# A change to a kernel

A Trainium2 kernel in raw Bass. Each change is traced through the code before it is run; then its result is given, and at the end why.

## The inputs

From the reference program:

~~~python
D_MODEL = 1024
BATCH = 1
SEQ = 256
DEPTH = 1
D_CONV = D_MODEL // 2
CONV_WIDTH = 31
M_INNER = D_MODEL // 2
M_HEADS = 4
M_HEAD_DIM = M_INNER // M_HEADS
QK_CONV_WIDTH = 4
CHUNK = 64
N_GROUPS = 4
E_PER_GROUP = 8
N_EXPERTS = N_GROUPS * E_PER_GROUP
TOP_K = 2
D_EXPERT = D_MODEL // 2
EXPERT_ROWS = 128
RMS_EPS = 1e-6
LN_EPS = 1e-5
IN_WIDTHS = (D_CONV, D_CONV, M_INNER, M_INNER, M_INNER, M_INNER, M_HEADS, M_HEADS, D_MODEL, D_MODEL)
D_IN = 2 * D_CONV + 4 * M_INNER + 2 * M_HEADS + 2 * D_MODEL
DEPTH_2 = 2
N_MIXERS = 2
GRID_W = 64
Q_BLOCK = 128
EPS = 1e-6
A_HEAD_DIM = 64
A_N_HEADS = D_MODEL // (2 * A_HEAD_DIM)
A_ROT = A_HEAD_DIM // 4
ROPE_THETA_1D = 500000.0
B_HEAD_DIM = 128
B_N_HEADS = D_MODEL // B_HEAD_DIM
B_N_KV = max(1, B_N_HEADS // 4)
B_GROUP = B_N_HEADS // B_N_KV
ROPE_THETA_AXIAL = 10000.0
D_FF = -(-8 * D_MODEL // (3 * 256)) * 256
N_A_LAYERS = (DEPTH_2 + 1) // 2
N_B_LAYERS = DEPTH_2 // 2
_drawn_inputs = setup_inputs
def setup_inputs(seed=0):
    out = dict(first_inputs(seed))
    for name, value in second_inputs(seed + 1).items():
        if name != "x":
            out[name + "_2"] = value
    return out
def setup_inputs(seed=0):
    import zlib
    import numpy as np
    out = dict(_drawn_inputs(seed))
    spreads = {}
    factors = {'b_ada': 2.771,
     'g_norm1': 8.0,
     'conv_dw_b': 7.345,
     'conv_ln_g': 8.0,
     'conv_ln_b': 8.0,
     'qk_conv_b': 8.0,
     'm_norm_g': 8.0,
     'g_norm2': 4.695,
     'b_rg': 8.0,
     'b_re': 8.0,
     'g_final': 2.686,
     'ada_b_2': 3.516,
     'norm1_g_2': 8.0,
     'norm2_g_2': 7.205,
     'a_lam_k1_2': 3.836,
     'a_lam_q2_2': 64.0,
     'a_lam_k2_2': 200.0,
     'a_subln_g_2': 8.0,
     'b_qnorm_g_2': 8.0,
     'b_knorm_g_2': 8.0,
     'final_g_2': 7.167}
    for name, (base, spread) in spreads.items():
        noise = np.random.default_rng([zlib.crc32(name.encode()), seed]).standard_normal(out[name].shape)
        drawn = base * np.exp(spread * noise) if base else spread * noise
        out[name] = __import__('jax').numpy.asarray(drawn.astype(out[name].dtype))
    for name, factor in factors.items():
        out[name] = (out[name] * factor).astype(out[name].dtype)
    return out
~~~

## The kernel

This version passes the check below. Parts that the changes do not touch are left out, as marked.

~~~python
from contextlib import ExitStack
import concourse.bass as bass
from concourse import mybir
F32 = mybir.dt.float32
F32R = mybir.dt.float32r
I32 = mybir.dt.int32
ALU = mybir.AluOpType
ACT = mybir.ActivationFunctionType
AX = mybir.AxisListType
P = 128
S = 256
TT = S // P
D = 1024
KC = D // P
DC = D // 2
CC = DC // P
NH = 4
CONV_W = 31
QK_W = 4
NG, EPG = 4, 8
NE = NG * EPG
R = 64
MAIN = NE
FIRST = 2
SPILL = 8
NBLK = MAIN + SPILL
BODY = 4
RMS_EPS = 1e-6
LN_EPS = 1e-5
A_HEADS, A_HD, A_ROT = 8, 64, 16
B_HEADS, B_KV, B_HD = 8, 2, 128
D_FF = 2816
FJ = D_FF // (2 * P)
LAM_INIT = 0.2
NS = 6
SLOT = 4096
PHASE = 10372
BIG = 1e30
def stream_plan():
    pairs = [1, 1, 2, 2, 2, 2, 2, 2, 1, 1]
    assert FIRST + sum(pairs) == 18
    plan = {f"ada{m}": 2 * m for m in range(FIRST)}
    m, g = FIRST, 2 * FIRST
    for j in range(10):
        plan[f"w_in{j}"] = g
        g += 1
        for _ in range(pairs[j]):
            plan[f"ada{m}"] = g
            m += 1
            g += 2
    for name, n in (("conv_out", 1), ("m_out", 1), ("w_out", 2), ("moe", 3 * NBLK), ("a_qkv", 6), ("a_o", 2),
                    ("ffn0", 2 * FJ), ("b_qkv", 3), ("b_o", 2), ("ffn1", 2 * FJ)):
        plan[name] = g
        g += n
    plan["end"] = g
    return plan, pairs
def gemm_plan():
    out = []
    out = [("glu_a", 0, "dve"), ("glu_a", 1, "dve"), ("glu_b", 0, "act"), ("glu_b", 1, "act")]
    out += [(n, j, "act") for n in ("q", "k", "v", "o") for j in range(2)]
# ... lines 61 to 71 stand in the diff
    out += [("bq", j, "act") for j in range(4)] + [("bkv", j, "act") for j in range(2)]
    out += [("bo", j, "dve") for j in range(4)]
    return out
def build(nc, a, out):
    plan, pairs_after = stream_plan()
    gplan = gemm_plan()
    gindex = {(n, j): k for k, (n, j, _) in enumerate(gplan)}
    emptied = []
    seen = {"act": 0, "dve": 0}
    for _, _, who in gplan:
        seen[who] += 1
        emptied.append(seen[who])
    mod_dram = nc.dram_tensor("mod_rows", [3, 6, D], F32, kind="Internal").ap()
    with ExitStack() as ctx:
        def sb(name, shape, dt=F32):
            return ctx.enter_context(nc.sbuf_tensor(name, shape, dt))
        def sem(name):
            return ctx.enter_context(nc.semaphore(name))
        bank = [ctx.enter_context(nc.psum_tensor(f"bank{i}", [P, 512], F32)) for i in range(8)]
        acc = bank[0:4]
        tpb = bank[4:6]
        sc = bank[6:8]
        score_banks = (sc, acc[2:4])
        def sb_parts(*parts_):
            with ExitStack() as place:
                return [place.enter_context(nc.sbuf_tensor(name, shape, F32R)) for name, shape in parts_]
        ring_low, = sb_parts(("ring_low", [P, NS, SLOT]))
        ring = sb("ring", [P, NS, SLOT])
        x = sb("x", [P, TT, D])
        hhi, = sb_parts(("h_high", [P, KC, S]))
        h = sb("h", [P, TT, D])
        hlo, = sb_parts(("h_low", [P, KC, S]))
        hT = sb("hT", [P, KC, S])
        mod = sb("mod", [P, 6, D])
        gvec = sb("gvec", [P, D])
        arow = sb("arow", [P, 2, D])
        part = sb("part", [P, 2, 512])
        ident = sb("ident", [P, P])
        ones = sb("ones", [P, P])
        sel = sb("sel", [P, 1])
        before = sb("before", [P, P])
        cap = sb("cap", [P, S])
        iota = sb("iota", [P, 2, R])
        iota4 = sb("iota4", [P, NG])
        iota32 = sb("iota32", [P, NE])
        iotab = sb("iotab", [P, SPILL, NE])
        rows = hT[0:45, 0:2, :].rearrange("p a n -> p (a n)")
        rows2 = hT[0:17, 2, 0:P]
        BP = 32
        biases = arow[BP:BP + 18, 0, :]
        HP = 96
        grow = arow[HP:HP + NH, :, :].rearrange("p a n -> p (a n)")[:, 0:6 * S].rearrange("p (a n) -> p a n", n=S)
        headsel = arow[HP:HP + NH, 1, 2 * S:D].rearrange("p (a n) -> p a n", n=P)
        col = sb("col", [P, CC, 45])
        csb = sb("csb", [P, 16, 32])
        subcol = sb("subcol", [P, 1])
# ... lines 128 to 134 left out
        bif = bifs[HP:HP + NH, :]
        ovf = sb("ovf", [1, SPILL + 1], I32)
        whi, fhi, flo = sb_parts(("w_high_part", [P, 3, 2048]), ("f_high", [P, 3, 2, S]), ("f_low", [P, 3, 2, S]))
        phase = sb("phase", [P, PHASE])
# ... lines 139 to 151 left out
        upad = view(CC * UP, CC, UP)
        uacc = view(CC * S, CC, S)
        cacc = view(CC * S, CC, S)
        qpad = view(CC * QP, CC, QP)
        kpad = view(CC * QP, CC, QP)
        vm = view(TT * NH * (P + 1), TT, NH, P + 1)
# ... lines 158 to 162 left out
        rmcol = view(16, 2, TT, NH)
        emcol = view(8, TT, NH)
# ... lines 165 to 167 left out
        uT = phase[:, 0:CC * S].rearrange("p (a b) -> p a b", b=S)
        hmT = qpad[:, :, 0:S]
        sga = h
# ... lines 171 to 198 left out
        ksb = view(TT * D, TT, D)
        vsb = view(TT * D, TT, D)
# ... lines 201 to 228 left out
        pool_step, block_step, dve_step, act_step = (sem(n) for n in ("pool_step", "block_step", "dve_step", "act_step"))
# ... lines 230 to 234 left out
        g_free = {"act": sem("gemm_free_act"), "dve": sem("gemm_free_dve")}
# ... lines 236 to 238 left out
        u_ready, ud_ready, usq_ready, ln_sqrt, un_ready, ut_ready = (
# ... lines 240 to 262 left out
        def slot(g, c, n):
            return ring[:, g % NS, 0:c * n].rearrange("p (c n) -> p c n", n=n)
# ... lines 265 to 276 left out
        def wait_empty(pe, k):
            if k >= 4:
                who = gplan[k - 4][2]
                pe.wait_ge(g_free[who], emptied[k - 4])
# ... lines 281 to 283 left out
        def bank_of(name, j):
            return acc[gindex[(name, j)] % 4]
        def filled(eng, name, j):
            eng.wait_ge(g_full, gindex[(name, j)] + 1)
        def read(eng, name, j):
            k = gindex[(name, j)]
            eng.wait_ge(g_free[gplan[k][2]], emptied[k])
# ... lines 291 to 294 left out
        def unit(kind, g, ring=ring):
            if kind == 2:
                return ring[:, g % NS, 0:2 * D].rearrange("p (c n) -> p c n", n=D)
            w = ring[:, g % NS, :].rearrange("p (c u n) -> p c u n", u=2, n=2 * P)
            return w[:, :, :, kind * P:(kind + 1) * P]
        def high(kind):
            if kind == 2:
                return whi[:, 2, :].rearrange("p (c n) -> p c n", n=D)
# ... lines 303 to 316 left out
        def _(sp):
# ... lines 318 to 329 left out
            def ada(n):
                w = a["w_ada"][0] if n < 12 else a["ada_w_2"][(n - 12) // 12]
                g = plan[f"ada{n // 2}"] + n % 2
                load(slot(g, KC, 512), kxn(w)[:, :, (n % 12) * 512:(n % 12 + 1) * 512], g)
# ... lines 334 to 336 left out
            sp.dma_start(mod[:, 0:FIRST, :], a["b_ada"][0:1, 0:FIRST * D].rearrange("o (v d) -> o v d", v=FIRST)
                         .broadcast_to([P, FIRST, D])).then_inc(bias0_in, 16)
            sp.dma_start(gvec[:, :], a["g_norm1"].broadcast_to([P, D])).then_inc(g0_in, 16)
# ... lines 340 to 348 left out
            for z in range(2):
                sp.dma_start(bif[:, z:z + 1], a["b_if"][0, NH * z:NH * z + NH].rearrange("(h o) -> h o", o=1))\
                  .then_inc(small_in, 16)
            sp.dma_start(wif, kxn(a["w_in"][0])[:, :, 6 * DC:6 * DC + 8]).then_inc(small_in, 16)
            sp.dma_start(biases[0:6, :], a["b_ada"].rearrange("l (v d) -> (l v) d", d=D)).then_inc(bias_in, 16)
            sp.dma_start(biases[6:18, :], a["ada_b_2"].rearrange("l (v d) -> (l v) d", d=D)).then_inc(bias_in, 16)
            n = 2 * FIRST
            for j in range(10):
                g = plan[f"w_in{j}"]
                c0 = j * 512 if j < 6 else j * 512 + 8
                load(slot(g, KC, 512), kxn(a["w_in"][0])[:, :, c0:c0 + 512], g)
# ... lines 360 to 363 left out
            load(slot(g, 4, D), kxn(a["w_conv_out"][0]), g)
            g = plan["m_out"]
            load(slot(g, 4, D), kxn(a["w_m_out"][0]), g)
            for j in range(2):
                g = plan["w_out"] + j
                load(slot(g, KC, 512), kxn(a["w_out"][0])[:, :, j * 512:(j + 1) * 512], g)
# ... lines 370 to 372 left out
            def expert(e, g, i=None):
                for m, w in enumerate((gate, up, down)):
                    load(slot(g + m, *((KC, 512) if m < 2 else (4, D))),
# ... lines 376 to 391 left out
            for j in range(6):
                g = plan["a_qkv"] + j
                load(slot(g, KC, 512), kxn(a["a_w_qkv_2"][0])[:, :, j * 512:(j + 1) * 512], g)
            for j in range(2):
                g = plan["a_o"] + j
                load(slot(g, KC, 512), kxn(a["a_w_o_2"][0])[:, :, j * 512:(j + 1) * 512], g)
            def ffn(l):
                wi = a["f_w_in_2"][l].rearrange("(c p) (u n) -> p c u n", p=P, u=2)
                wo = a["f_w_out_2"][l].rearrange("(j m p) n -> j p m n", p=P, m=2)
# ... lines 401 to 405 left out
                def dn(j, g, i=None):
                    load(slot(g, 2, D), wo[bass.ds(j, 1)].rearrange("o p m n -> p (o m) n"), g, i, 6)
# ... lines 408 to 416 left out
            for j in range(3):
                g = plan["b_qkv"] + j
                load(slot(g, KC, 512), kxn(a["b_w_qkv_2"][0])[:, :, j * 512:(j + 1) * 512], g)
            for j in range(2):
                g = plan["b_o"] + j
                load(slot(g, KC, 512), kxn(a["b_w_o_2"][0])[:, :, j * 512:(j + 1) * 512], g)
            ffn(1)
        @block.gpsimd
        def _(pool):
# ... lines 426 to 429 left out
            def settle():
                pool.wait_ge(pool_step, steps[0])
            step(pool.memset(ident[:, :], 0.0))
            settle()
# ... lines 434 to 437 left out
            for q in range(4):
                settle()
                step(pool.memset(selall[32 * q:32 * q + 1, :], 1.0))
                step(pool.memset(sel[32 * q:32 * q + 1, :], 1.0))
            settle()
# ... lines 443 to 452 left out
            settle()
# ... lines 454 to 465 left out
            settle()
# ... lines 467 to 470 left out
            def load_mod(l, v):
                wait_stored(pool, 6 * l + v)
                pool.dma_start(mod[:, v, :], mod_dram[l, v:v + 1, :].broadcast_to([P, D])).then_inc(mod_in[v], 16)
# ... lines 474 to 476 left out
            def load_gain(n):
# ... lines 478 to 484 left out
                pool.dma_start(gain_at[n], gains[n].broadcast_to([P, D])).then_inc(g_in[n in (3, 5, 7)], 16)
            def root(n_out, src, tmp_, width, eps, done):
                step(pool.tensor_scalar(tmp_, src, 1.0 / width, eps, ALU.mult, ALU.add))
                settle()
                n = tmp_.shape[-1]
                pool.tensor_tensor(n_out, tmp_, half[:, 0:1].to_broadcast([P, n]), ALU.pow).then_inc(done, 1)
            def norm_root(n):
                pool.wait_ge(sq_done, TT * (n + 1))
                root(rstd[:, n, :], stat[:, n, :], stat2[:, n, :], D, RMS_EPS, rstd_done)
# ... lines 494 to 597 left out
        def _(pe):
# ... lines 599 to 603 left out
            def fill(srcs, idn=P):
# ... lines 605 to 607 left out
                for j, (src, c0) in enumerate(srcs):
                    rows_, cols_ = src.shape[0], src.shape[-1]
                    last = pe.transpose(tpb[k % 2][0:cols_, c0:c0 + rows_], src, ident[0:rows_, 0:rows_])
# ... lines 611 to 623 left out
            def partial(m):
                for w in range(2):
# ... lines 626 to 632 left out
                    s = slot(g, KC, 512)
# ... lines 634 to 665 left out
            def by_weights(name, j, g):
                o = output(name, j)
                s = slot(g, KC, 512)
                for b in range(2):
                    for k in range(KC):
                        c0 = (2 * j + b) * P
                        last = pe.matmul(o[:, b * S:(b + 1) * S], s[:, k, c0:c0 + P], hT[:, k, :],
# ... lines 673 to 676 left out
            def by_tokens(name, j, t, lhs, rhs, kc):
                o = output(name, j)
                for k in range(kc):
                    last = pe.matmul(o[:, :], lhs[:, k, t * P:(t + 1) * P], rhs[:, k, :],
                                     start=(k == 0), stop=(k == kc - 1))
                    if k == 0:
                        pay(last)
                last.then_inc(g_full, 1)
            partial(0)
            pe.wait_ge(rows_in, 16 * 7)
            fill([(rows[:, c * P:(c + 1) * P], 45 * c) for c in range(CC)])
# ... lines 688 to 696 left out
            for z in range(2):
                for k in range(KC):
                    last = pe.matmul(tpb[0][HP:HP + NH, z * S:(z + 1) * S], wif[:, k, 4 * z:4 * z + 4], hT[:, k, :],
                                     start=(k == 0), stop=(k == KC - 1))
            last.then_inc(gates_full, 1)
            names = ["glu_a", "glu_b", "q", "k", "v", "o", "ga", "ga", "gb", "gb"]
            m = FIRST
            held = []
            for j, name in enumerate(names):
                g = plan[f"w_in{j}"]
                wait_item(pe, g)
                for u in range(2):
                    if j < 4:
                        by_weights(name, u, g)
                    else:
                        by_tokens(name, u if j < 6 else 2 * (j % 2) + u, u, hT, slot(g, KC, 512), KC)
                owed[0] += 1
                if held:
                    combine(held.pop(0))
                for _ in range(pairs_after[j]):
                    if held:
                        combine(held.pop(0))
                    partial(m)
                    held.append(m)
                    m += 1
            combine(held.pop(0))
            def channel_sum(name, ready, n, src):
                o = output(name, 0)
                pe.wait_ge(ready, n)
                for c in range(CC):
                    last = pe.matmul(o[:, 0:S], ones[:, :], src[:, c, :], start=(c == 0), stop=(c == CC - 1))
                    if c == 0:
                        pay(last)
                last.then_inc(g_full, 1)
            channel_sum("lnsum", u_ready, CC, uacc)
            channel_sum("lnvar", usq_ready, 1, cacc)
            pe.wait_ge(gr_ready, 1)
            pe.wait_ge(row_done, 36)
            k = n_tp[0]
            pe.wait_ge(tp_free, k - 1)
            for z in range(2):
                for t in range(TT):
                    c0 = (z * TT + t) * NH
                    last = pe.transpose(tpb[k % 2][0:P, c0:c0 + NH], grow[:, 4 + z, t * P:(t + 1) * P], ident[HP:HP + NH, HP:HP + NH])
            last.then_inc(tp_full, 1)
            n_tp[0] += 1
            def scores(hd):
                if hd == 0:
                    pe.wait_ge(qk_silu, 2 * CC)
                    pe.wait_ge(part_sb, 36)
                if hd >= 2:
                    pe.wait_ge(pt_ready, hd - 1)
                q_, k_ = qpad[:, hd, 0:S], kpad[:, hd, 0:S]
                pe.matmul(sc[hd % 2][:, 0:S], k_[:, 0:P], q_, start=True, stop=True)
                pe.matmul(sc[hd % 2][:, S:S + P], k_[:, P:S], q_[:, P:S], start=True, stop=True).then_inc(st_full, 1)
                o = output("negg", hd)
                pe.matmul(o[:, 0:S], headsel[:, hd, :], grow[:, 3, :], start=True, stop=True).then_inc(g_full, 1)
            def numerator(hd):
                o = output("num", hd)
                pe.wait_ge(pt_ready, hd + 1)
                w = pt[:, hd % 2, :]
                pe.matmul(o[:, 0:P + 1], w[:, 0:P], vm[:, 0, hd, :], start=True, stop=True)
# ... lines 759 to 775 stand in the diff
                fill([(hm[:, t, hd * P:(hd + 1) * P], hd * P) for hd in range(NH)])
            turned()
            g = plan["m_out"]
            wait_item(pe, g)
            for t in range(TT):
                for n in range(2):
                    by_tokens("yb", 2 * t + n, t, hmT, slot(g, 4, D)[:, :, n * 512:(n + 1) * 512], CC)
            owed[0] += 1
            pe.wait_ge(merged, 1)
            for t in range(TT):
                for u in range(2):
                    fill([(h[:, t, (4 * u + c) * P:(4 * u + c + 1) * P], c * P) for c in range(4)])
            turned()
            def project(name, out_, lhs=hT):
                for n in range(2):
                    g = plan[name] + n
                    wait_item(pe, g)
                    for t in range(TT):
                        by_tokens(out_, 2 * n + t, t, lhs, slot(g, KC, 512), KC)
                    owed[0] += 1
            project("w_out", "wo")
            norm_turn(1)
            pe.wait_ge(wr_in, 64)
            o = output("route", 0)
            for t in range(TT):
                for k in range(KC):
                    last = pe.matmul(o[:, 36 * t:36 * t + 36], hT[:, k, t * P:(t + 1) * P], wr[:, k, :],
                                     start=(k == 0), stop=(k == KC - 1))
            last.then_inc(g_full, 1)
            o = output("rank", 0)
            pe.wait_ge(m_ready, 1)
            pe.matmul(o[:, 0:NE], before[:, :], mm_[:, 0, :], start=True, stop=True)
            pe.matmul(o[:, NE:2 * NE], ones[:, :], mm_[:, 0, :], start=True, stop=False)
            pe.matmul(o[:, NE:2 * NE], before[:, :], mm_[:, 1, :], start=False, stop=True)
            pe.matmul(o[:, 2 * NE:3 * NE], ones[:, :], mm_[:, 0, :], start=True, stop=False)
            pe.matmul(o[:, 2 * NE:3 * NE], ones[:, :], mm_[:, 1, :], start=False, stop=True).then_inc(g_full, 1)
            pe.wait_ge(g_free["dve"], used_before("aq"))
            pe.wait_ge(tr_done, 1)
            pe.wait_ge(y_done, 1)
            for t in range(TT):
                for n in range(2):
                    pe.matmul(acc[2 * t + n][:, :], trs[:, 0:P], ysb[:, :], start=True, stop=False)
            def gather(half_, b, done, picked):
                pe.wait_ge(pw_ready, picked)
                if done is not None:
                    pe.wait_ge(ga_done, done)
                for c in range(4):
                    for t in range(TT):
                        k = 4 * half_ + c
                        last = pe.matmul(tpb[0][:, c * P:(c + 1) * P], h[:, t, k * P:(k + 1) * P], psel[:, b, t, :],
                                         start=(t == 0), stop=(t == TT - 1))
                last.then_inc(ga_full, 1)
            gather(0, 0, None, 2)
            gather(1, 0, 1, 2)
            def scatter(first, stop=False):
                for t in range(TT):
# ... lines 832 to 839 left out
            def four_blocks(i):
                for q in range(BODY):
# ... lines 842 to 847 left out
                    for m in range(2):
                        wait_item(pe, g + m, i, per)
                        s = slot(g + m, KC, 512)
# ... lines 851 to 874 left out
                    s = slot(g + 2, 4, D)
# ... lines 876 to 895 left out
            for n, name in enumerate(("aq", "ak", "av")):
                for j in range(2):
                    g = plan["a_qkv"] + 2 * n + j
                    wait_item(pe, g)
                    for t in range(TT):
                        by_tokens(name, 2 * j + t, t, hT, slot(g, KC, 512), KC)
# ... lines 902 to 909 left out
            def a_scores(hd):
                if hd == 0:
                    read(pe, "av", 3)
# ... lines 913 to 957 left out
            def swiglu(l):
# ... lines 959 to 996 left out
                pe.wait_ge(g_free["dve"], used_before("bq" if l == 0 else None))
# ... lines 998 to 1007 left out
            for j in range(3):
                g = plan["b_qkv"] + j
                wait_item(pe, g)
                for t in range(TT):
                    by_tokens("bq" if j < 2 else "bkv", 2 * (j % 2) + t, t, hT, slot(g, KC, 512), KC)
# ... lines 1013 to 1035 left out
            read(pe, "bkv", 1)
# ... lines 1037 to 1042 left out
        def _(act):
# ... lines 1044 to 1049 left out
            def chunks(bank_):
                return bank_[:, :].rearrange("p (c n) -> p c n", c=4)
            def to_feature_major(dst):
                for t in range(TT):
                    for u in range(2):
                        empty(lambda b: act.copy(dst[:, 4 * u:4 * u + 4, t * P:(t + 1) * P], chunks(b)))
            def squares(n):
                for t in range(TT):
                    wait_x(act, n, t)
                    act.activation(h[:, t, :], x[:, t, :], ACT.Square, accum_out=stat[:, n, t:t + 1]).then_inc(sq_done, 1)
            def take(name, j, dst, src, func=ACT.Copy, scale=1.0):
                filled(act, name, j)
                act.activation(dst, src(bank_of(name, j)), func, scale=scale).then_inc(g_free["act"], 1)
            two = lambda b: b[:, :].rearrange("p (c n) -> p c n", c=2)
            whole = lambda b: b[:, :]
            def vectors(b):
                act.activation(csb[:, :, :], b[:, 0:16].unsqueeze(2).to_broadcast([P, 16, 32]), ACT.Silu).then_inc(csb_ready, 1)
                return act.activation(subcol[:, :], b[:, 16:17], ACT.Copy, scale=1.0 - LAM_INIT)
            empty(vectors)
            squares(0)
            empty(lambda b: act.copy(col[:, :, :], b[:, 0:CC * 45].rearrange("p (c n) -> p c n", c=CC)))
            to_feature_major(hT)
            act.wait_ge(gates_done, 2)
            act.activation(grow[:, 2, :], grow[:, 2, :], ACT.Exp).then_inc(act_step, 1)
            act.wait_ge(act_step, 1)
            act.activation(grow[:, 2, :], grow[:, 2, :], ACT.Ln, bias=1.0).then_inc(gx_done, 1)
            for j in range(2):
                take("glu_b", j, cacc[:, 2 * j:2 * j + 2, :], two, ACT.Sigmoid)
            for name, pad in (("q", qpad), ("k", kpad)):
                for j in range(2):
                    if name == "q" and j == 0:
                        act.wait_ge(consts, 1)
                    take(name, j, pad[:, 2 * j:2 * j + 2, QK_W - 1:QP], two)
            for c in range(CC):
                act.wait_ge(qk_conv, c + 1)
                act.activation(qpad[:, c, 0:S], cacc[:, c, :], ACT.Silu).then_inc(qk_silu, 1)
            for t in range(TT):
                take("v", t, vm[:, t, :, 0:P], chunks)
            for c in range(CC):
                act.wait_ge(qk_conv, CC + c + 1)
                act.activation(kpad[:, c, 0:S], cacc[:, c, :], ACT.Silu).then_inc(qk_silu, 1)
            for t in range(TT):
                take("o", t, so[:, t, :], whole, ACT.Sigmoid)
            for j in range(4):
                take("ga", j, sga[:, j % 2, (j // 2) * 512:(j // 2 + 1) * 512], whole, ACT.Sigmoid)
            for j in range(4):
                take("gb", j, sgb[:, j % 2, (j // 2) * 512:(j // 2 + 1) * 512], whole, ACT.Sigmoid)
            act.wait_ge(ud_ready, 1)
            act.activation(cacc[:, :, :], uacc[:, :, :], ACT.Square).then_inc(usq_ready, 1)
            filled(act, "lnvar", 0)
            act.activation(ln[:, 1, :], bank_of("lnvar", 0)[:, 0:S], ACT.Sqrt, bias=eps5[:, 0:1], scale=1.0 / DC)\
               .then_inc(g_free["act"], 1)
            def columns(b):
                act.activation(emcol[:, :, :], b[:, 8:16].rearrange("p (t h) -> p t h", t=TT), ACT.Exp, scale=-1.0)\
                   .then_inc(act_step, 1)
# ... lines 1105 to 1116 stand in the diff
                def gained(b):
                    for hd in range(NH):
                        last = act.activation(hmT[:, hd, t * P:(t + 1) * P], b[:, hd * P:(hd + 1) * P], ACT.Identity,
                                              scale=col[:, hd, 34:35])
                    return last
                empty(gained)
            to_feature_major(hT)
            squares(1)
            to_feature_major(hT)
            act.wait_ge(g_exp, 1)
            act.activation(rs_[:, :, 4:8], rs_[:, :, 4:8], ACT.Exp).then_inc(act_step, 1)
            act.wait_ge(g_exp, 2)
            act.activation(rs_[:, :, 20:21], rs_[:, :, 20:21], ACT.Exp).then_inc(act_step, 1)
            def gathered(half_, b, n):
                act.wait_ge(ga_full, n)
                act.copy(xg[:, b, 4 * half_:4 * half_ + 4, :], chunks(tpb[0])).then_inc(ga_done, 1)
            gathered(0, 0, 1)
            gathered(1, 0, 2)
            def four_blocks(i):
                for q in range(BODY):
                    act.wait_ge(gu_full, i * BODY + (q + 1))
                    act.activation(sg, sc[0][:, 0:256], ACT.Silu).then_inc(silu_done, 1)
                    gathered(q % 2, 1 - q // 2, i * BODY + (q + 3))
            with act.Fori(0, MAIN // BODY) as i:
                four_blocks(i)
            act.wait_ge(ovf_ready, 1)
            spilled = act.value_load(ovf[0:1, SPILL:SPILL + 1], min_val=0, max_val=SPILL)
            with act.If(spilled > 0):
                with act.Fori(MAIN // BODY, NBLK // BODY) as i:
                    four_blocks(i)
            squares(2)
            squares(3)
            to_feature_major(hT)
            for name, dst in (("aq", qsb), ("ak", ksb), ("av", vsb)):
                for j in range(4):
                    take(name, j, dst[:, j % 2, (j // 2) * 512:(j // 2 + 1) * 512], whole,
                         scale=A_HD ** -0.5 if name == "aq" else 1.0)
            act.wait_ge(lam_ready, 1)
            act.activation(lam[:, 0:2], lam[:, 0:2], ACT.Exp).then_inc(lam_exp, 1)
            to_feature_major(qT)
            to_feature_major(kT)
            def a_exp(hd):
                act.wait_ge(mx_done, hd + 1)
                for c in range(2):
                    for t in range(TT):
                        j = 2 * c + t
                        act.activation(ex[:, hd % 2, c, t, :], score_banks[hd % 2][c][:, t * S:(t + 1) * S], ACT.Exp,
                                       bias=nmx[:, hd % 2, j:j + 1], accum_out=ssum[:, hd % 2, j:j + 1]).then_inc(e_done, 1)
            def weights_turned(hd):
                empty(lambda b: act.copy(wT[:, hd % 2, :, :], b[:, :].rearrange("p (j n) -> p j n", j=2)))
            a_exp(0)
            for hd in range(A_HEADS):
                if hd + 1 < A_HEADS:
                    a_exp(hd + 1)
                weights_turned(hd)
            act.wait_ge(pv_read, A_HEADS)
            act.activation(ksb[:, :, :], osb[:, :, :], ACT.Square).then_inc(o_sq, 1)
            for t in range(TT):
                for u in range(2):
                    empty(lambda b: act.activation(hT[:, 4 * u:4 * u + 4, t * P:(t + 1) * P], chunks(b), ACT.Identity,
                                                   scale=subcol[:, 0:1]))
            squares(4)
            to_feature_major(hT)
            def swiglu(l):
# ... lines 1181 to 1184 left out
                def silu(m, v):
                    act.wait_ge(f_full, v)
                    act.activation(fs[:, m, :], sc[m][:, 0:S], ACT.Silu).then_inc(fs_done, 1)
# ... lines 1188 to 1217 left out
            read(act, "bq", 3)
# ... lines 1219 to 1221 left out
            read(act, "bkv", 1)
# ... lines 1223 to 1225 left out
            def b_exp(hd):
                act.wait_ge(mx_done, A_HEADS + hd + 1)
                for t in range(TT):
                    act.activation(ex[:, hd % 2, 0, t, :], sc[hd % 2][:, t * S:(t + 1) * S], ACT.Exp,
                                   bias=nmx[:, hd % 2, t:t + 1], scale=B_HD ** -0.5,
# ... lines 1231 to 1246 left out
        def _(dve):
# ... lines 1248 to 1252 left out
            def settle(n=None):
                dve.wait_ge(dve_step, steps[0] if n is None else n)
# ... lines 1255 to 1284 left out
            def norm(n, l, k, first):
# ... lines 1286 to 1291 left out
                for t in range(TT):
                    settle(s[t])
                    dve.tensor_tensor(h[:, t, :], h[:, t, :], mod[:, sh, :], ALU.add).then_inc(h_done, 1)
            dve.wait_ge(consts, 1)
            dve.tensor_copy(headsel[:, :, :], bc(ident[HP:HP + NH, HP:HP + NH].unsqueeze(2), [NH, NH, P])).then_inc(dve_step, 1)
# ... lines 1297 to 1305 left out
            step(dve.tensor_scalar(li, tpb[0][HP:HP + NH, 0:S], bif[:, 0:1], None, ALU.add))
            dve.tensor_scalar(lf, tpb[0][HP:HP + NH, S:2 * S], bif[:, 1:2], None, ALU.add).then_inc(gates_done, 1)
            dve.wait_ge(gates_done, 1)
            dve.scalar_tensor_tensor(lt, lf, -1.0, lf, ALU.mult, ALU.min).then_inc(gates_done, 1)
            def gate_scans():
                dve.wait_ge(gx_done, 1)
                step(dve.scalar_tensor_tensor(lf, lf, 0.0, lt, ALU.min, ALU.subtract))
                settle()
                one = bc(ones[HP:HP + NH, 0:1], [NH, S])
                step(dve.tensor_tensor_scan(mr, one, lf, 0.0, ALU.mult, ALU.add))
                settle()
                step(dve.tensor_tensor(rr, li, mr, ALU.subtract))
                settle()
                step(dve.tensor_tensor_scan(lt, rr, rr, 0.0, ALU.max, ALU.max))
                settle()
# ... lines 1321 to 1323 left out
            def taps(pad, dst, j0, j1, width, col0, stride, bias_col, key, done=None):
                for j in range(j0, j1):
                    for c in range(CC):
                        w = col[:, c, col0 + stride * j:col0 + stride * j + 1]
                        src = pad[:, c, j:j + S]
                        if j == 0:
                            ins = dve.tensor_scalar(dst[:, c, :], src, w, col[:, c, bias_col:bias_col + 1], ALU.mult, ALU.add)
                        else:
                            settle(last_of[key, c])
                            ins = dve.scalar_tensor_tensor(dst[:, c, :], src, w, dst[:, c, :], ALU.mult, ALU.add)
                        if j == width - 1 and done is not None:
                            ins.then_inc(done, 1)
                        else:
                            last_of[key, c] = step(ins)
            def u_taps(j0, j1):
                taps(upad, uacc, j0, j1, CONV_W, 0, 1, 31, "u", u_ready)
            def q_conv(z):
                read(dve, ("q", "k")[z], 1)
                if z:
                    dve.wait_ge(qk_silu, CC)
                taps((qpad, kpad)[z], cacc, 0, QK_W, QK_W, 35 + z, 2, 43 + z, ("q", "k")[z], qk_conv)
            def glu():
                for j in range(2):
                    filled(dve, "glu_a", j)
                    read(dve, "glu_b", j)
                    two = bank_of("glu_a", j)[:, :].rearrange("p (c n) -> p c n", c=2)
                    dve.tensor_tensor(upad[:, 2 * j:2 * j + 2, CONV_W - 1:UP], two, cacc[:, 2 * j:2 * j + 2, :], ALU.mult)\
                       .then_inc(g_free["dve"], 1)
                read(dve, "glu_a", 1)
            dve.wait_ge(tp_free, 2)
            slices = {2: gate_scans, 3: glu, 4: lambda: q_conv(0), 5: lambda: u_taps(0, 3), 6: lambda: q_conv(1)}
            slices.update({7 + i: (lambda i=i: u_taps(3 + 3 * i, 6 + 3 * i if i < 9 else CONV_W)) for i in range(10)})
            for m in range(FIRST, 18):
                parts(m)
                if m in slices:
                    slices[m]()
                rows_(m)
            filled(dve, "lnsum", 0)
            dve.tensor_scalar(ln[:, 0, :], bank_of("lnsum", 0)[:, 0:S], 1.0 / DC, None, ALU.mult).then_inc(g_free["dve"], 1)
            read(dve, "lnsum", 0)
            dve.wait_ge(u_ready, CC)
            dve.tensor_tensor(uacc[:, :, :], uacc[:, :, :], bc(ln[:, 0:1, :], [P, CC, S]), ALU.subtract).then_inc(ud_ready, 1)
            def exponents(hd):
                if hd == 0:
                    dve.wait_ge(tp_free, 7)
                filled(dve, "negg", hd)
                o = bank_of("negg", hd)
                dve.scalar_tensor_tensor(arg[:, hd % 2, 0:S], o[:, 0:S], rmcol[:, 0, 0, hd:hd + 1], cap[:, :], ALU.add, ALU.min)
                dve.scalar_tensor_tensor(arg[:, hd % 2, S:S + P], o[:, P:S], rmcol[:, 0, 1, hd:hd + 1], cap[:, 0:P],
                                         ALU.add, ALU.min).then_inc(g_free["dve"], 1)
            def weigh(hd):
                dve.wait_ge(e_ready, hd + 1)
                dve.wait_ge(st_full, hd + 1)
                dve.scalar_tensor_tensor(pt[:, hd % 2, :], sc[hd % 2][:, 0:384], float(P) ** -0.5, arg[:, hd % 2, :],
                                         ALU.mult, ALU.mult).then_inc(pt_ready, 1)
            def finish(hd):
                filled(dve, "num", hd)
                v = nb[:, hd % 2, :, :]
                dve.tensor_copy(v, bank_of("num", hd)[:, 0:258].rearrange("p (t n) -> p t n", t=TT)).then_inc(g_free["dve"], 1)
                read(dve, "num", hd)
                den = mst[:, 32:34].unsqueeze(2)
                step(dve.scalar_tensor_tensor(den, v[:, :, P:P + 1], -1.0, v[:, :, P:P + 1], ALU.mult, ALU.max))
                settle()
                step(dve.tensor_tensor(den, den, emcol[:, :, hd:hd + 1], ALU.max))
                settle()
                step(dve.reciprocal(mst[:, 34:36], mst[:, 32:34]))
# ... lines 1390 to 1408 stand in the diff
            settle()
            dve.tensor_tensor(hv, hv, bc(mst[:, 0:8].unsqueeze(2), [P, 8, P]), ALU.subtract).then_inc(hm_c, 1)
            dve.wait_ge(hm_sq, 1)
            cv = cacc[:, :, :].rearrange("p a (b n) -> p (a b) n", n=P)
            dve.tensor_reduce(mst[:, 8:16], cv, AX.X, ALU.add).then_inc(hm_var, 1)
            dve.wait_ge(hm_c, 1)
            dve.wait_ge(hm_rstd, 1)
            step(dve.tensor_tensor(hv, hv, bc(mst[:, 24:32].unsqueeze(2), [P, 8, P]), ALU.mult))
# ... lines 1417 to 1428 stand in the diff
                    o = sgb[:, t, n * 512:(n + 1) * 512]
                    dve.tensor_tensor(o, bank_of("yb", 2 * t + n)[:, :], o, ALU.mult).then_inc(g_free["dve"], 1)
            read(dve, "yb", 3)
            dve.tensor_tensor(h[:, :, :], h[:, :, :], sgb, ALU.add).then_inc(merged, 1)
            def residual(name, l):
                dve.wait_ge(mod_in[2], 16 * (l + 1))
                for n in range(2):
                    for t in range(TT):
                        filled(dve, name, 2 * n + t)
                        dve.tensor_tensor(tmp[:, t, :], bank_of(name, 2 * n + t)[:, :], mod[:, 2, n * 512:(n + 1) * 512],
                                          ALU.mult).then_inc(g_free["dve"], 1)
                        read(dve, name, 2 * n + t)
                        xs = x[:, t, n * 512:(n + 1) * 512]
                        ins = dve.tensor_tensor(xs, xs, tmp[:, t, :], ALU.add)
                        if n == 1:
                            ins.then_inc(x_done, 1)
            def add_sums(l):
                dve.wait_ge(mod_in[5], 16 * (l + 1))
                for t in range(TT):
                    for n in range(2):
                        s = step(dve.tensor_tensor(tmp[:, n, :], acc[2 * t + n][:, :], mod[:, 5, n * 512:(n + 1) * 512], ALU.mult))
                        settle(s)
                        xs = x[:, t, n * 512:(n + 1) * 512]
                        ins = dve.tensor_tensor(xs, xs, tmp[:, n, :], ALU.add)
                        if n == 1:
                            ins.then_inc(x_done, 1)
            gain(1, 0, 4)
            residual("wo", 0)
            norm(1, 0, 1, False)
            dve.memset(hh, 0.0).then_inc(hh_done, 1)
            dve.memset(trs, 0.0).then_inc(tr_done, 1)
            dve.memset(ysb, 0.0).then_inc(y_done, 1)
            filled(dve, "route", 0)
            dve.wait_ge(wr_in, 64)
            c = lambda i, n=1: rs_[:, :, i:i + n]
            dve.tensor_tensor(lg, bank_of("route", 0)[:, 0:72].rearrange("p (t n) -> p t n", t=TT),
                              bc(rbias.unsqueeze(1), [P, TT, 36]), ALU.add).then_inc(g_free["dve"], 1)
            read(dve, "route", 0)
            gl = lg[:, :, 0:NG]
            def now(ins):
                step(ins)
                settle()
            now(dve.tensor_reduce(c(16), gl, AX.X, ALU.max))
            dve.tensor_tensor(c(4, 4), gl, bc(c(16), [P, TT, NG]), ALU.subtract).then_inc(g_exp, 1)
            now(dve.tensor_tensor(c(8, 4), gl, bc(c(16), [P, TT, NG]), ALU.is_equal))
            now(dve.scalar_tensor_tensor(c(8, 4), c(8, 4), -64.0, bc(iota4[:, :].unsqueeze(1), [P, TT, NG]), ALU.mult, ALU.add))
            now(dve.tensor_reduce(c(17), c(8, 4), AX.X, ALU.min))
            now(dve.tensor_tensor(c(12, 4), c(8, 4), bc(c(17), [P, TT, NG]), ALU.is_equal))
            now(dve.tensor_scalar(c(8, 4), c(12, 4), 1.0, BIG, ALU.subtract, ALU.mult))
            for t in range(TT):
                g8 = ml[:, t, :].rearrange("p (g e) -> p g e", g=NG)
                le = lg[:, t, NG:36].rearrange("p (g e) -> p g e", g=NG)
                step(dve.tensor_tensor(g8, le, bc(rs_[:, t, 12:16].unsqueeze(2), [P, NG, EPG]), ALU.mult))
            settle()
            for t in range(TT):
                g8 = ml[:, t, :].rearrange("p (g e) -> p g e", g=NG)
                step(dve.tensor_tensor(g8, g8, bc(rs_[:, t, 8:12].unsqueeze(2), [P, NG, EPG]), ALU.add))
            settle()
# ... lines 1487 to 1504 left out
            filled(dve, "rank", 0)
            dve.tensor_copy(rk, bank_of("rank", 0)[:, 0:3 * NE].rearrange("p (a n) -> p a n", a=3)).then_inc(g_free["dve"], 1)
            read(dve, "rank", 0)
# ... lines 1508 to 1566 left out
            settle()
            dve.tensor_reduce(lam[:, 0:2], lamv[:, 0:3:2, :], AX.X, ALU.add).then_inc(lam_ready, 1)
            def rotate(x1, x2, cos, sin, t4, last=None):
# ... lines 1570 to 1573 left out
                settle()
# ... lines 1575 to 1579 left out
            for z, (src, name) in enumerate(((qsb, "aq"), (ksb, "ak"))):
                read(dve, name, 3)
# ... lines 1582 to 1597 left out
            def a_combine(hd):
# ... lines 1599 to 1606 left out
                for t in range(TT):
                    settle(s_[t])
# ... lines 1609 to 1633 left out
            def swiglu(l):
                base, f0 = plan[f"ffn{l}"], 2 * FJ * l
                for u in range(2):
                    dve.wait_ge(x_high, 2 * l + u + 1)
                    c0 = slice(4 * u, 4 * u + 4)
                    dve.tensor_tensor(hlo[:, c0, :], hT[:, c0, :], hhi[:, c0, :].bitcast(F32), ALU.subtract).then_inc(x_low, 1)
# ... lines 1640 to 1673 left out
            for z, (src, heads) in enumerate(((qsb, B_HEADS), (ksb, B_KV))):
# ... lines 1675 to 1679 left out
                read(dve, ("bq", "bkv")[z], (3, 1)[z])
# ... lines 1681 to 1738 left out
def kernel(**inputs):
# ... lines 1740 to 1750 left out
    out = nc.dram_tensor("out_0", (1, S, D), F32, kind="ExternalOutput").ap()
# ... lines 1752 to 1754 left out
~~~

## The check

Each version is built for the chip and then run in the instruction-level simulator with its race detector on. The run must end, and the outputs must be finite and agree with the reference within bounds. A version can fail by a data race, a semaphore race, a deadlock, NaN or inf, wrong values, a read of memory that it has not written, or a refusal by the build. The simulator fills memory that was never written with NaN and refuses most reads of bytes that still belong to an earlier tile.

## Change 1, to the kernel above

~~~diff
--- before.py
+++ after.py
@@ -61,11 +61,12 @@
     out += [(n, j, "act") for n in ("ga", "gb") for j in range(4)]
     out += [("lnsum", 0, "dve"), ("lnvar", 0, "act")]
     for h in range(NH):
-        out += [("negg", h, "dve")]
-        if h >= 1:
-            out += [("num", h - 1, "dve")]
-    out += [("num", NH - 1, "dve")]
-    out += [(n, j, "dve") for n in ("ya", "yb", "wo") for j in range(4)]
+        if h == 0:
+            out += [("negg", 0, "dve"), ("negg", 1, "dve")]
+        out += [("ya", h, "dve"), ("num", h, "dve")]
+        if h + 2 < NH:
+            out += [("negg", h + 2, "dve")]
+    out += [(n, j, "dve") for n in ("yb", "wo") for j in range(4)]
     out += [("route", 0, "dve"), ("rank", 0, "dve")]
     out += [(n, j, "act") for n in ("aq", "ak", "av") for j in range(4)]
     out += [("ao", j, "dve") for j in range(4)]
@@ -759,17 +760,16 @@
                 pe.matmul(o[:, P + 1:2 * (P + 1)], w[:, P:S], vm[:, 0, hd, :], start=True, stop=False)
                 pe.matmul(o[:, P + 1:2 * (P + 1)], w[:, S:S + P], vm[:, 1, hd, :], start=False, stop=True)\
                     .then_inc(g_full, 1)
-            for hd in range(NH):
-                scores(hd)
-                if hd >= 1:
-                    numerator(hd - 1)
-            numerator(NH - 1)
             g = plan["conv_out"]
+            scores(0)
+            scores(1)
             wait_item(pe, g)
             pe.wait_ge(ut_ready, CC)
-            for t in range(TT):
-                for n in range(2):
-                    by_tokens("ya", 2 * t + n, t, uT, slot(g, 4, D)[:, :, n * 512:(n + 1) * 512], CC)
+            for hd in range(NH):
+                by_tokens("ya", hd, hd // 2, uT, slot(g, 4, D)[:, :, (hd % 2) * 512:(hd % 2 + 1) * 512], CC)
+                numerator(hd)
+                if hd + 2 < NH:
+                    scores(hd + 2)
             owed[0] += 1
             pe.wait_ge(hm_ready, 1)
             for t in range(TT):
@@ -1105,12 +1105,13 @@
                 return act.copy(rmcol[:, :, :, :], b[:, 0:16].rearrange("p (z t h) -> p z t h", z=2, t=TT))
             empty(columns)
             for hd in range(NH):
+                if hd == 2:
+                    act.wait_ge(un_ready, 1)
+                    for c in range(CC):
+                        act.activation(uT[:, c, :], uacc[:, c, :], ACT.Silu, bias=col[:, c, 33:34], scale=col[:, c, 32:33])\
+                           .then_inc(ut_ready, 1)
                 read(act, "negg", hd)
                 act.activation(arg[:, hd % 2, :], arg[:, hd % 2, :], ACT.Exp).then_inc(e_ready, 1)
-            act.wait_ge(un_ready, 1)
-            for c in range(CC):
-                act.activation(uT[:, c, :], uacc[:, c, :], ACT.Silu, bias=col[:, c, 33:34], scale=col[:, c, 32:33])\
-                   .then_inc(ut_ready, 1)
             act.wait_ge(hm_c, 1)
             act.activation(cacc[:, :, :], hm[:, :, :].rearrange("p t (a n) -> p (t a) n", a=2), ACT.Square).then_inc(hm_sq, 1)
             for t in range(TT):
@@ -1390,19 +1391,27 @@
                 settle()
                 step(dve.tensor_tensor(hm[:, :, hd * P:(hd + 1) * P], v[:, :, 0:P], bc(mst[:, 34:36].unsqueeze(2), [P, TT, P]),
                                        ALU.mult))
+            def gated(j):
+                t, c0 = j // 2, (j % 2) * 512
+                filled(dve, "ya", j)
+                o = sga[:, t, c0:c0 + 512]
+                dve.tensor_tensor(o, bank_of("ya", j)[:, :], o, ALU.mult).then_inc(g_free["dve"], 1)
             exponents(0)
             exponents(1)
-            for hd in range(NH):
-                weigh(hd)
-                finish(hd)
-                if hd + 2 < NH:
-                    exponents(hd + 2)
             read(dve, "lnvar", 0)
             step(dve.reciprocal(ln[:, 0, :], ln[:, 1, :]))
             settle()
             dve.wait_ge(ud_ready, 1)
             dve.tensor_tensor(uacc[:, :, :], uacc[:, :, :], bc(ln[:, 0:1, :], [P, CC, S]), ALU.mult).then_inc(un_ready, 1)
+            read(dve, "gb", 3)
+            for hd in range(NH):
+                weigh(hd)
+                gated(hd)
+                finish(hd)
+                if hd + 2 < NH:
+                    exponents(hd + 2)
             hv = hm[:, :, :].rearrange("p t (a n) -> p (t a) n", n=P)
+            settle()
             step(dve.tensor_reduce(mst[:, 0:8], hv, AX.X, ALU.add))
             settle()
             step(dve.tensor_scalar(mst[:, 0:8], mst[:, 0:8], 1.0 / P, None, ALU.mult))
@@ -1417,12 +1426,6 @@
             settle()
             read(dve, "o", 1)
             dve.tensor_tensor(hm[:, :, :], hm[:, :, :], so, ALU.mult).then_inc(hm_ready, 1)
-            read(dve, "gb", 3)
-            for t in range(TT):
-                for n in range(2):
-                    filled(dve, "ya", 2 * t + n)
-                    o = sga[:, t, n * 512:(n + 1) * 512]
-                    dve.tensor_tensor(o, bank_of("ya", 2 * t + n)[:, :], o, ALU.mult).then_inc(g_free["dve"], 1)
             for t in range(TT):
                 for n in range(2):
                     filled(dve, "yb", 2 * t + n)
~~~

### Trace

1. The hunks, in order.
   - `gemm_plan`: the `negg`/`num`/`ya` entries are reordered. This touches `gindex`, `emptied`, and the `acc` bank of each entry.
   - PE: `scores(0)` and `scores(1)` go first, then the wait for `conv_out` and `ut_ready`, then per head `ya`, `num`, `scores(hd+2)`. This touches `acc`, `sc`, `uT`, `g_full`, `st_full`.
   - ACT: the four Silu writes of `uT` move before head 2's exponential. This touches `un_ready`, `ut_ready`, `arg`.
   - DVE: the layer-norm finish moves ahead of the heads, `gated(hd)` sits inside the head loop, and a `settle()` precedes the reduce of `hv`. This touches `ln`, `uacc`, `sga`.
   - DVE: the old `ya` loop and its `read(dve, "gb", 3)` are removed below; the read reappears above.

2. Plan indices. Entries 0-3 are glu, 4-11 q/k/v/o, 12-19 ga/gb, 20 lnsum, 21 lnvar. The new block is 22 negg0, 23 negg1, 24 ya0, 25 num0, 26 negg2, 27 ya1, 28 num1, 29 negg3, 30 ya2, 31 num2, 32 ya3, 33 num3. The old block was eight entries and then four `ya`, so `yb` still starts at 34 and every later bank and count is unchanged.

3. Does each engine follow that order? PE issues negg0, negg1, then ya0, num0, negg2; ya1, num1, negg3; ya2, num2; ya3, num3. DVE issues `exponents(0)`, `exponents(1)`, then gated0, finish0, exponents2; gated1, finish1, exponents3; gated2, finish2; gated3, finish3. Both equal the plan, and every new entry is "dve", so `emptied` counts the frees in issue order. `g_full` and `g_free["dve"]` agree.

4. Banks, index mod 4: negg0 2, negg1 3, ya0 0, num0 1, negg2 2, ya1 3, num1 0, negg3 1, ya2 2, num2 3, ya3 0, num3 1. `wait_empty` looks back four: ya0 waits for lnsum, num0 for lnvar (ACT), negg2 for negg0, ya1 for negg1, num1 for ya0, negg3 for num0, ya2 for negg2, num2 for ya1, ya3 for num1, num3 for negg3. Every reader of a bank is finished before PE writes it again. The Trainium skill's PSUM page says two engines in the same bank and quadrant collide; these waits separate them.

5. Is there a cycle at the start? PE does scores 0 and 1, then `pe.wait_ge(ut_ready, CC)`. ACT runs `columns`, waits for negg0 and negg1 to be read, exponentiates both, then waits `un_ready`. DVE runs exponents 0 and 1, `read(dve, "lnvar", 0)`, the reciprocal, the multiply that raises `un_ready`. The lnvar free comes from ACT's Sqrt, which precedes `columns` on ACT, and none of that needs PE beyond scores 1. So `un_ready` rises, then `ut_ready` reaches 4, and PE goes on. No cycle here.

6. Middle trip, hd = 1.
   - DVE needs num0 for finish0; `numerator(0)` waits `pt_ready` 1, given by `weigh(0)` earlier on DVE.
   - `scores(2)` waits `pt_ready` 1; negg2 then lets `exponents(2)` run, and `weigh(1)` needs `e_ready` 2 and `st_full` 2, both already there.
   - ya1 needs negg1 freed, long done; num1 needs `pt_ready` 2.
   - `scores(3)` waits `pt_ready` 2, and negg3 waits for finish0's free.

   Last trips: `weigh(2)` needs `e_ready` 3, given by ACT after negg2 is read. ya3 needs finish1's free. num3 needs `pt_ready` 4 from `weigh(3)`, which comes after finish2, which needs num2 only. The chain runs to its end.

7. Double buffers. `pt[:, 0]` is written again by `weigh(2)` after `finish(0)` waited for num0, so PE's read is over. `arg[:, 0]` is overwritten by `exponents(2)` after `weigh(0)` read it: `finish(0)` in between waits for num0, which PE issues only after `pt_ready` 1; and ACT's exponential is covered by `e_ready` 1. `sc[0]` is refilled by `scores(2)` after `pt_ready` 1, the end of DVE's read.

8. Could `uT` be written while something else lives in its bytes? `uT` is `phase[:, 0:1024]`. `upad`, of 4·286 = 1144 columns, is a likely holder of the same bytes. Its last readers are the `u_taps`; DVE waits `u_ready` CC before the subtract, and `un_ready` follows. ACT waits `un_ready`, so that use is ordered.
   `arg`, `pt` and `nb` are now live together with `uT`, where formerly they were dead before it. Their definitions and `view` are left out, so their offsets cannot be checked. The printed lines show no overlap.

9. `uacc`: the multiply in place follows ACT's Square, because lnvar depends on `usq_ready` and DVE waits for lnvar's free. ACT reads `uacc` after `un_ready`, and no printed line writes it during the heads. `ln[:, 0]` is rewritten by the reciprocal; its earlier read is the subtract. ACT's Square also waited `ud_ready`, so that subtract finished before lnvar existed.

10. Same-engine reads. The vector-engine page says the pipeline drain does not make a read after write safe without a wait. The reciprocal is a `step` followed by `settle()`. The multiply reads `uacc` written by the subtract and waits `ud_ready`. The reduce over `hv` reads `hm` written by `finish(3)`; formerly the settle after the reciprocal covered that, and now the added `settle()` does. The scratch in `mst` is settled between its writers and readers inside `finish`.

11. `gated(j)`: t = j//2 and column half j%2, and PE computes `hd // 2` and `hd % 2`, the same pair. ACT stored the gate at `sga[:, j % 2, (j // 2) * 512...]`, token half then column half, which matches. `read(dve, "gb", 3)` precedes the loop and, on the one ACT counter, covers all four ga frees. The operands are one PSUM and one SBUF tensor, legal for DVE. Later `h + sgb` reads `sga` after `read(dve, "yb", 3)`, a higher count of the same semaphore than any `ya` free, so the write is complete.

12. Weights: `wait_item(pe, g)` for conv_out precedes ya0, and `owed[0] += 1` stays after ya3, so the slot is paid by m_out's first matmul as before. The `scores` and `numerator` calls between contain no `pay`, and conv_out's `owed[0] += 1` comes only after the head loop, so the `pay` calls in ya0 to ya3 do not release the slot early. `hmT` over `qpad` is written after `hm_c`, later than every `weigh`, whose `st_full` waits cover PE's reads of `qpad`.

13. Weighing. Plan, PE and DVE orders agree, the banks are guarded, no wait cycle appears, and the lost ordering before the reduce is replaced. The riskiest new access is ACT's early write of `uT` while the heads still run; `act.wait_ge(un_ready, 1)` closes it against the convolution. The remaining doubt is the left-out placement of `arg`, `pt` and `nb`. The forecast is a pass.

Verdict before the run: it passes the check (chance of passing: 87 in 100).

### Result

The version passed the check.

## Why change 1 passed

A near version failed with a data race:

~~~text
RaceCondition: Single-core race (core 0)
READ(phase) without proper synchronization with prior op WRITE(phase) which is DVE instruction #285, but this READ is only synchronized with DVE instructions through #284.
Prior Instruction I-6104 : DVE TensorTensor wait:S[dve_step]>=169 out=[dt.float32@phase_set+6680:[[10372, 128], [512, 2], [1, 128]]] in=[dt.float32@phase_set+9114:[[10372, 128], [129, 2], [1, 128]], dt.float32@phase_set+9494:[[10372, 128], [1, 2], [0, 128]]] op=AluOpType.mult  update:S[dve_step]++1
[cut]
~~~

From that version to this one:

~~~diff
--- before.py
+++ after.py
@@ -1412,4 +1412,5 @@
                     exponents(hd + 2)
             hv = hm[:, :, :].rearrange("p t (a n) -> p (t a) n", n=P)
+            settle()
             step(dve.tensor_reduce(mst[:, 0:8], hv, AX.X, ALU.add))
             settle()
~~~

The easiest break is DVE reading its own result. `finish(hd)` ends with a `step(...)` write of `hm[:, :, hd * P:(hd + 1) * P]` and no wait after it; after head 3 the next consumer is `dve.tensor_reduce(mst[:, 0:8], hv, AX.X, ALU.add)`.

In the kernel before the change, `step(dve.reciprocal(ln[:, 0, :], ln[:, 1, :]))` and its `settle()` stood between them, and that settle also waited for the last `hm` write. Change 1 moves that pair ahead of the head loop, so the cover goes with it; the added `settle()` before the reduce restores it.

The near version lacks only that line. Its prior op #285 is a multiply with output pattern `[512, 2], [1, 128]` and an input of row stride 129, which fits the product written in `finish`. The read is synchronized only through #284. The message cuts the reader; it is likely the reduce over `hv`.

The rule comes from the message, and the Trainium skill's vector-engine page agrees: the drain does not make a same-engine read after write safe.

The rest holds because plan, PE and DVE share one order, and because `act.wait_ge(un_ready, 1)` precedes the writes of `uT`.

On a chip. No chip run of this version is shown, and a pass in the simulator leaves that open.

The trace in hindsight. Step 10 decided it: the lost cover and its replacement before the reduce of `hv` are what the near run tests. Step 13 ranked the early write of `uT` as riskiest; the near run broke at the reduce instead.

Step 8 left the placement of `arg`, `pt` and `nb` open because `view` and its lines are left out, and its holder of the `uT` bytes was a guess. The message puts `nb` for head 3 at 9114, clear of `uT` in columns 0 to 1023. For `arg` and `pt` no offset is printed; the pass shows no fault in the simulator. Step 12 took `pay` and `output` partly unseen.

To carry over. When a block holding a wait is moved away from between a VectorE write and a later VectorE read of the same bytes, check which earlier writes that wait also covered, and that another wait still stands before the read.
